# A change to a kernel

A Trainium2 kernel in Tile. Each change is traced through the code before it is run; then its result is given, and at the end why.

## The inputs

From the reference program:

~~~python
D_MODEL = 1024
BATCH = 1
SEQ = 1024
DEPTH = 2
DEC_BATCH = 8
DEC_SEQ = 4
PAST_LEN = 1024
PAGE_SIZE = 128
N_BRANCH = 4
BRANCH_W = D_MODEL // 2
POOL_WINDOWS = (2, 4, 8, 16)
POOL_GROUPS = len(POOL_WINDOWS)
POOL_GC = BRANCH_W // POOL_GROUPS
POOL_BUF = max(POOL_WINDOWS) - 1
SCONV_K = 3
CCONV_K = 31
HEAD_DK = 64
HEAD_DV = 2 * HEAD_DK
N_HEADS = BRANCH_W // HEAD_DV
ATTN_SCALE = HEAD_DK ** -0.5
ROPE_THETA = 10000.0
Q_BLOCK = 128
EPS = 1e-6
IN_SIZES = (BRANCH_W, 3 * BRANCH_W, 2 * BRANCH_W, N_HEADS * 2 * HEAD_DK, N_HEADS * 2 * HEAD_DK, N_HEADS * HEAD_DV, N_BRANCH * BRANCH_W, N_BRANCH * D_MODEL)
N_IN = sum(IN_SIZES)
kernel_name = 'hybrid_pool_conv_diffattn_step'
_drawn_inputs = setup_inputs
def setup_inputs(seed: int = 0) -> dict:
    key = jax.random.key(seed)
    ks = iter(jax.random.split(key, 32))
    def nrm(shape, sc):
        return jax.random.normal(next(ks), shape, jnp.float32) * sc
    n_pages = PAST_LEN // PAGE_SIZE
    n_used = DEC_BATCH * n_pages
    n_pool = n_used + n_used // 4
    page_table = jax.random.permutation(next(ks), n_pool)[:n_used].reshape(DEC_BATCH, n_pages).astype(jnp.int32)
    return {
        'x_prompt': nrm((BATCH, SEQ, D_MODEL), 1.0),
        'x_sample': nrm((DEC_BATCH, DEC_SEQ, D_MODEL), 1.0),
        'cache_k': nrm((DEPTH, n_pool, PAGE_SIZE, N_HEADS, 2, HEAD_DK), 1.0),
        'cache_v': nrm((DEPTH, n_pool, PAGE_SIZE, N_HEADS, HEAD_DV), 1.0),
        'page_table': page_table,
        'state_pool': nrm((DEPTH, DEC_BATCH, POOL_BUF, BRANCH_W), 1.0),
        'state_sconv': nrm((DEPTH, DEC_BATCH, SCONV_K - 1, BRANCH_W), 1.0),
        'state_cconv': nrm((DEPTH, DEC_BATCH, CCONV_K - 1, BRANCH_W), 0.5),
        'c_prompt': nrm((BATCH, D_MODEL), 1.0),
        'c_sample': nrm((DEC_BATCH, D_MODEL), 1.0),
        'w_ada': nrm((DEPTH, D_MODEL, 3 * D_MODEL), 0.5 * D_MODEL ** -0.5),
        'b_ada': nrm((DEPTH, 3 * D_MODEL), 0.01),
        'g_pre': 1.0 + nrm((DEPTH, D_MODEL), 0.05),
        'g_post': 1.0 + nrm((DEPTH, D_MODEL), 0.05),
        'w_in': nrm((DEPTH, D_MODEL, N_IN), D_MODEL ** -0.5),
        'w_pool': nrm((DEPTH, POOL_GROUPS, POOL_GC, POOL_GC), POOL_GC ** -0.5),
        'pool_scale': 1.0 + nrm((DEPTH, BRANCH_W), 0.1),
        'w_sconv': nrm((DEPTH, SCONV_K, BRANCH_W), SCONV_K ** -0.5),
        'w_cconv': nrm((DEPTH, CCONV_K, BRANCH_W), CCONV_K ** -0.5),
        'b_cconv': nrm((DEPTH, BRANCH_W), 0.01),
        'g_cnorm': 1.0 + nrm((DEPTH, BRANCH_W), 0.05),
        'b_cnorm': nrm((DEPTH, BRANCH_W), 0.01),
        'lambda_qk': nrm((DEPTH, 4, HEAD_DK), 0.1),
        'g_subln': 1.0 + nrm((DEPTH, HEAD_DV), 0.05),
        'w_branch': nrm((DEPTH, N_BRANCH, BRANCH_W, D_MODEL), BRANCH_W ** -0.5),
        'w_o': nrm((DEPTH, D_MODEL, D_MODEL), D_MODEL ** -0.5),
    }
def setup_inputs(seed=0):
    import zlib
    import numpy as np
    out = dict(_drawn_inputs(seed))
    spreads = {}
    factors = {'g_post': 2.696,
     'b_cconv': 8.0,
     'g_cnorm': 6.752,
     'b_cnorm': 59.437,
     'lambda_qk': 7.467,
     'g_subln': 6.191,
     'pool_scale': 4.757}
    for name, (base, spread) in spreads.items():
        noise = np.random.default_rng([zlib.crc32(name.encode()), seed]).standard_normal(out[name].shape)
        drawn = base * np.exp(spread * noise) if base else spread * noise
        out[name] = __import__('jax').numpy.asarray(drawn.astype(out[name].dtype))
    for name, factor in factors.items():
        out[name] = (out[name] * factor).astype(out[name].dtype)
    return out
~~~

## The kernel

This version passes the check below. Parts that the changes do not touch are left out, as marked.

~~~python
import math
from collections import deque
from contextlib import ExitStack
import concourse.bass as bass
import concourse.tile as tile
from concourse import mybir
from concourse._compat import with_exitstack
F32 = mybir.dt.float32
F32R = mybir.dt.float32r
BF16 = mybir.dt.bfloat16
I32 = mybir.dt.int32
AF = mybir.ActivationFunctionType
# ... lines 13 to 15 left out
D = 1024
SEQ = 1024
DEPTH = 2
NB = 8
NT = 4
NS = NB * NT
T = SEQ + NS
TB = T // 3
NPR = SEQ - 2 * TB
KC = D // P
HD = 64
NH = 4
PAST = 1024
PAGE = 128
NPG = PAST // PAGE
# ... lines 31 to 35 left out
O_A, O_B, O_C, O_HB = 0, 512, 1024, 1536
O_VAL, O_GL = 2048, 2560
O_Q, O_K, O_V = 3072, 3584, 4096
O_MG, O_MRG = 4608, 6656
BR_A, BR_B, BR_C, BR_D = 0, 1, 2, 3
MERGE_ORDER = (BR_A, BR_B, BR_D, BR_C)
def layer_units():
    at = lambda o, i: ("in", o + i * P)
    kvq = lambda h: [at(O_K, h), at(O_V, h), at(O_Q, h)]
    mgd = lambda h: at(O_MG + BR_D * 512, h)
    mgb = lambda c: at(O_MG + BR_B * 512, c)
    c_, h_, b_ = (lambda c, o=o: at(o, c) for o in (O_C, O_HB, O_B))
    gl = lambda c: [at(O_GL, c), at(O_VAL, c)]
# ... lines 49 to 62 left out
VEC = {}
# ... lines 64 to 69 left out
CST = {}
# ... lines 71 to 76 left out
def step_kernel(ctx, tc, xT, wst, wada, kc, vc, ptab, stp, sts, stc, cT, vecs, wpool, lamqk, cst, rope,
                y_o, k_o, v_o, pp_o, sp_o, cp_o, ps_o, ss_o, cs_o):
    nc = tc.nc
    ve, sc, gp, te, sp = nc.vector, nc.scalar, nc.gpsimd, nc.tensor, nc.sync
# ... lines 81 to 88 left out
    LEFT, RIGHT = "left", "right"
# ... lines 90 to 108 left out
    hv = const("hv", DEPTH, 14)
# ... lines 110 to 127 left out
    def cv(name, l, i=0, n=1):
        o, _ = VEC[name]
# ... lines 130 to 134 left out
    class Ring:
        def __init__(self, pool, nst, nhl):
            self.pool, self.nst, self.nhl = pool, nst, nhl
            self.q, self.fin, self.st, self.hl = [], [], {}, {}
            self.nd = self.ns = 0
        def add(self, src):
            self.q.append(src)
            self.fin.append(False)
            return len(self.q) - 1
        def pump(self, upto, eng=None):
            while True:
                while self.nd < min(len(self.q), self.ns + self.nst):
                    t = self.pool("wst", 1024, bufs=self.nst)
                    sp.dma_start(out=t, in_=self.q[self.nd])
                    self.st[self.nd] = t
                    self.nd += 1
                i = self.ns
                if i >= self.nd or i > upto or (i >= self.nhl and not self.fin[i - self.nhl]):
                    return
                st = self.st.pop(i)
                hi, lo = self.pool("whi", 1024, bufs=self.nhl), self.pool("wlo", 1024, bufs=self.nhl)
                sc.activation(out=R(hi), in_=st, func=AF.Copy)
                (eng or ve).tensor_tensor(out=R(lo), in0=st, in1=hi, op=ALU.subtract)
                self.hl[i] = (hi, lo)
                self.ns += 1
        def get(self, i, k=KC):
            assert i in self.hl, (i, self.ns, self.nd)
            return self.hl[i]
        def done(self, i, eng=None, ahead=2):
            self.fin[i] = True
            del self.hl[i]
# ... lines 166 to 175 stand in the diff
            pr.append((wh[:, k], xh[:, k, c0:c0 + n]))
            pr.append((wh[:, k], xl[:, k, c0:c0 + n]))
            pr.append((wl[:, k], xh[:, k, c0:c0 + n]))
        return pr
    side, fill, later, nxt = deque(), deque(), deque(), deque()
    def step_side(n=1):
        for _ in range(n):
            while side:
                try:
                    next(side[0])
# ... lines 186 to 191 stand in the diff
    def step_fill(n):
        for _ in range(n):
            if fill:
                fill.popleft()[1]()
    def drain_fill(tag=None):
        while fill and (tag is None or any(t == tag for t, _ in fill)):
            fill.popleft()[1]()
    def after_item():
        while later:
            later.popleft()()
        while nxt:
            later.append(nxt.popleft())
# ... lines 204 to 207 left out
        sc.activation(out=ct2, in_=ct, func=AF.Tanh, scale=0.5)
        ve.scalar_tensor_tensor(out=ct2, in0=ct2, scalar=1.0, in1=ct, op0=ALU.add, op1=ALU.mult)
        ve.tensor_scalar(out=ct2, in0=ct2, scalar1=0.5, scalar2=None, op0=ALU.mult)
        ve.tensor_copy(out=R(scs[:, :, 0:9]), in_=ct2)
        ve.tensor_tensor(out=R(scs[:, :, 9:18]), in0=ct2, in1=scs[:, :, 0:9], op=ALU.subtract)
    def ada_unit(ring, idx, kq, acc):
        hi, lo = ring.get(idx)
        for k2 in range(2):
            k = kq * 2 + k2
            for w in (hi, lo):
                te.matmul(out=acc[:18, :], lhsT=R(scs[:, k]), rhs=R(w[:, k2 * 512:(k2 + 1) * 512]),
                          start=k == 0 and w is hi, stop=k == 7 and w is lo)
        ring.done(idx, ahead=3)
    def ada_close(l, n, acc, m18):
        pb = ms(72).rearrange("p (a b) -> p a b", b=18)
        for j in range(4):
            sc.activation(out=m18, in_=acc[:18, j * P:(j + 1) * P], func=AF.Copy)
            te.transpose(out=pb[:, j], in_=m18, identity=ident[:18, :18])
        m = modT[l][:, 4 * n:4 * n + 4]
        sc.activation(out=adat, in_=pb[:, :, 9:18], func=AF.Copy)
        ve.tensor_tensor(out=m, in0=pb[:, :, 0:9], in1=adat, op=ALU.add)
        ve.tensor_tensor(out=m, in0=m, in1=cv("b_ada", l, 4 * n, 4).unsqueeze(2).to_broadcast([P, 4, 9]), op=ALU.add)
    def make_A(l):
        g = cv("g_pre", l, 0, 8).unsqueeze(2).to_broadcast([P, 8, 9])
        ve.scalar_tensor_tensor(out=Am, in0=modT[l][:, 8:16], scalar=1.0, in1=g, op0=ALU.add, op1=ALU.mult)
    def make_G(l):
        g = cv("g_post", l, 0, 8).unsqueeze(2).to_broadcast([P, 8, 9])
        ve.tensor_tensor(out=GG, in0=modT[l][:, 16:24], in1=g, op=ALU.mult)
# ... lines 236 to 242 left out
        pb = ms(n)
        te.matmul(out=pb, lhsT=ones, rhs=ssq, start=True, stop=True)
        sc.activation(out=out, in_=pb, func=AF.Sqrt, bias=epsc, scale=scale)
        ve.reciprocal(out=out, in_=out)
# ... lines 247 to 255 left out
    def norm_apply(l, b, x, t, rs, hh, hl):
        cl = slice(b * TB, (b + 1) * TB)
        n = npr(b)
        ve.tensor_tensor(out=t, in0=x, in1=rs.unsqueeze(1).to_broadcast([P, KC, TB]), op=ALU.mult)
# ... lines 260 to 262 left out
        for k in range(KC):
            ve.tensor_scalar(out=t[:, k, :n], in0=t[:, k, :n], scalar1=Am[:, k, 0:1], scalar2=modT[l][:, k, 0:1],
                             op0=ALU.mult, op1=ALU.add)
            if k % 4 == 3:
                s = slice(k - 3, k + 1)
                sc.activation(out=R(hh[:, s, cl]), in_=t[:, s], func=AF.Copy)
                ve.tensor_tensor(out=R(hl[:, s, cl]), in0=t[:, s], in1=hh[:, s, cl], op=ALU.subtract)
    def setup():
        sp.dma_start(out=vec, in_=vecs)
        sp.dma_start(out=pt, in_=ptab)
        gp.memset(ones, 1.0)
        gp.memset(epsc, EPS)
        ve.tensor_copy(out=identb, in_=ident)
        ve.tensor_copy(out=maskb, in_=cc("mask"))
        ve.tensor_copy(out=maskdb, in_=cc("maskdec", 64))
        ve.tensor_copy(out=R(shr), in_=cc("shift"))
    def setup_lambda(l, lq):
        lam_init = 0.8 - 0.6 * math.exp(-0.3 * l)
        sp.dma_start(out=lq, in_=lamqk[l].unsqueeze(0).to_broadcast([P, 4, HD]))
        ve.tensor_tensor(out=lq[:, 0:2], in0=lq[:, 0::2], in1=lq[:, 1::2], op=ALU.mult)
        ve.tensor_reduce(out=lamt[:, 0:2], in_=lq[:, 0:2], axis=AX.X, op=ALU.add)
        sc.activation(out=lamt[:, 2:4], in_=lamt[:, 0:2], func=AF.Exp)
        ve.tensor_tensor(out=lamt[:, 0:1], in0=lamt[:, 3:4], in1=lamt[:, 2:3], op=ALU.subtract)
        ve.tensor_scalar(out=nlam[l], in0=lamt[:, 0:1], scalar1=-lam_init, scalar2=None, op0=ALU.add)
# ... lines 287 to 289 left out
        for o, name, f, w in ((0, "pool_scale", 0.5, 4), (4, "g_cnorm", 0.5, 4), (8, "b_cnorm", 0.5, 4),
                              (12, "g_subln", 0.5 * (1.0 - lam_init), 1)):
            ve.tensor_scalar(out=hv[:, l, o:o + w], in0=cv(name, l, 0, w), scalar1=f, scalar2=None, op0=ALU.mult)
    ada_q, ada_tail = deque(), deque()
    def layer(l, pos, h, near, far):
        hh, hl, hpool = h
# ... lines 296 to 298 left out
        def drive(units, sides=1, fills=(0,), order=None):
            items = order or [(u, b) for u in range(len(units)) for b in range(3)]
            left = {u: 3 for u in range(len(units))}
            for n, (u, b) in enumerate(items):
                key, ev = units[u]
# ... lines 304 to 310 stand in the diff
                if left[u] == 0:
# ... lines 312 to 318 stand in the diff
        knew, qsv = ep("knew", NH, NS), ep("qsv", NH, NS)
        vnew, gds = ep("vnew", NH, P, rows=NS), ep("gds", NH, NS)
        wn, fin, sqd, qf, rsd = ep("wn", P), ep("fin", 64), ep("sqd", 64), ep("qf", 64), ep("rsd", 64)
        sqs = ep("sqs", 256)
        qp_ = Pool(f"qp{l}", near, reuse_waits="tile")
# ... lines 324 to 330 stand in the diff
            dh, dl = (kh, kl) if is_k else (qh, ql)
            st = {}
            def ev(b, pb):
                if b == 0:
                    t = qp_("rop", 4 * TB) if is_k or h else qp_("tbb", T)
                    st["t"] = t.rearrange("p (a b) -> p a b", b=TB)
                sw, rr = st["t"][:, 2 + b % (2 if is_k or h else 1)], st["t"][:, b % 2]
                c = slice(b * TB, (b + 1) * TB)
                for g in range(4):
                    sc.activation(out=sw[32 * (g ^ 1):32 * (g ^ 1) + 32], in_=pb[32 * g:32 * g + 32], func=AF.Copy)
                ve.tensor_tensor(out=rr, in0=pb, in1=cosT[:, c], op=ALU.mult)
                gp.tensor_tensor(out=sw, in0=sw, in1=sinT[:, c], op=ALU.mult)
                ve.tensor_tensor(out=rr, in0=rr, in1=sw, op=ALU.add)
                n = npr(b)
                cp = slice(b * TB, b * TB + n)
                sc.activation(out=R(dh[:, cp]), in_=rr[:, :n], func=AF.Copy)
                ve.tensor_tensor(out=R(dl[:, cp]), in0=rr[:, :n], in1=dh[:, cp], op=ALU.subtract)
                if is_k:
                    gp.dma_start(out=k_o[l, h, :, c], in_=rr)
                if b == 2:
                    sc.activation(out=(knew if is_k else qsv)[:, h], in_=rr[:, n:], func=AF.Copy)
            return ev
        def ev_v(h):
            st = {}
            def tr(t0, t1):
                def f():
                    vcm = st["t"]
# ... lines 358 to 363 left out
                    sc.activation(out=R(vh[:, t0:t1]), in_=pb[:, :n], func=AF.Copy)
                    ve.tensor_tensor(out=R(vl[:, t0:t1]), in0=pb[:, :n], in1=vh[:, t0:t1], op=ALU.subtract)
                    if t1 == 8:
                        sc.activation(out=vnew[:, h], in_=pb[:NS, 3], func=AF.Copy)
                        vdone[h] = True
                return f
            def ev(b, pb):
                if b == 0:
                    st["t"] = ep("ms", T)
                vcm = st["t"]
                c = slice(b * TB, (b + 1) * TB)
                sc.activation(out=vcm[:, c], in_=pb, func=AF.Copy)
                gp.dma_start(out=v_o[l, h, :, c], in_=vcm[:, c])
                nxt.append(tr((0, 2, 5)[b], (2, 5, 8)[b]))
# ... lines 378 to 383 stand in the diff
                if b == 2:
                    sc.activation(out=gds[:, h], in_=gd[:, SEQ:], func=AF.Copy)
            return ev
        def attn(h):
            E = [[ep(f"e{2 * i + j}", 1024) for j in range(2)] for i in range(2)]
            wt = [ep(f"e{4 + i}", 4, 256) for i in range(4)]
            od, msq = ep("od", 1056), ep("ms", T)
            def wtp(lo, k):
                return wt[2 * lo + k // 4][:, k % 4]
            def a_part(qb):
                n = (qb + 1) * P
                q0 = qb * P
                s = sml[:, qb % 4]
                S = [psS(f"s{j}", 1024) for j in range(2)]
                for j in range(2):
                    r = slice(64 * j, 64 * j + 64)
                    q1 = slice(q0, q0 + P)
                    for c0 in range(0, n, 512):
                        w = min(512, n - c0)
                        wp_ = max(w, 256)
                        out = S[j][:, c0:c0 + wp_]
                        ks = slice(c0, c0 + wp_)
                        gemm(out, [(qh[r, q1], kh[r, ks]), (qh[r, q1], kl[r, ks])], last=False)
# ... lines 407 to 412 stand in the diff
                for j in range(2):
                    sc.activation(out=E[qb % 2][j][:, :n], in_=S[j][:, :n], func=AF.Exp, bias=s[:, 2 + j:3 + j], scale=0.125,
                                  accum_out=s[:, 4 + j:5 + j])
                ve.reciprocal(out=s[:, 6:8], in_=s[:, 4:6])
                ve.tensor_scalar(out=s[:, 7:8], in0=s[:, 7:8], scalar1=nlam[l], scalar2=None, op0=ALU.mult)
                e0, e1 = E[qb % 2][0][:, :n], E[qb % 2][1][:, :n]
                ve.tensor_scalar(out=e0, in0=e0, scalar1=s[:, 6:7], scalar2=None, op0=ALU.mult)
                ve.scalar_tensor_tensor(out=e0, in0=e1, scalar=s[:, 7:8], in1=e0, op0=ALU.mult, op1=ALU.add)
            def t_part(qb):
                e0 = E[qb % 2][0]
                if qb % 2 == 0:
                    for lo in range(2):
                        gp.memset(wtp(lo, qb + 1)[:, 0:P], 0.0)
                c = slice((qb % 2) * P, (qb % 2) * P + P)
                for k0 in range(0, qb + 1, 4):
                    n = min(4, qb + 1 - k0)
                    pb = ms().rearrange("p (a b) -> p a b", b=P)
                    for k in range(n):
                        te.transpose(out=pb[:, k], in_=e0[:, (k0 + k) * P:(k0 + k + 1) * P], identity=ident)
                    hi, lo = wt[k0 // 4][:, :n, c], wt[2 + k0 // 4][:, :n, c]
                    sc.activation(out=R(hi), in_=pb[:, :n], func=AF.Copy)
                    ve.tensor_tensor(out=R(lo), in0=pb[:, :n], in1=hi, op=ALU.subtract)
            def pv(s):
                pb = ms(256)
                pr = []
                for k in range(2 * s + 2):
                    pr += [(vh[:, k], wtp(0, k)), (vh[:, k], wtp(1, k)), (vl[:, k], wtp(0, k))]
                gemm(pb, pr)
                sc.activation(out=od[:, s * 256:s * 256 + 256], in_=pb, func=AF.Copy)
                sc.activation(out=sqs, in_=pb, func=AF.Square)
            def stat(s):
# ... lines 444 to 460 stand in the diff
            for i in range(4):
# ... lines 462 to 480 stand in the diff
            def strided(t, rows, o, dims):
                f = t[rows]
# ... lines 483 to 489 stand in the diff
                for j in range(2):
                    r = slice(64 * j, 64 * j + 64)
                    src = qsv[r, 2 * p + i].rearrange("p (t b) -> p b t", b=NB)
                    dst = [strided(qp[i], r, x * 64 + j * 32, [[132, 8], [1, 4]]) for x in range(2)]
# ... lines 494 to 515 stand in the diff
            yield
# ... lines 517 to 522 stand in the diff
            osb = dsm[:, 768:1024]
            pr = [pt_[64 * x:64 * x + 64] for x in range(2)]
            for x in range(2):
                for hf in range(2):
                    c = slice(hf * 512, hf * 512 + 512)
                    pb = ms()
# ... lines 529 to 535 stand in the diff
                h = 2 * p + x
                gp.memset(qf, 0.0)
                for j in range(2):
# ... lines 539 to 544 left out
            for x in range(2):
# ... lines 546 to 548 left out
                sc.activation(out=pe[:, 1024:1056], in_=Sn, func=AF.Copy)
# ... lines 550 to 552 left out
                ve.reciprocal(out=s[:, 4:5], in_=s[:, 2:3])
                ve.tensor_tensor(out=s[:, 4:5], in0=s[:, 4:5], in1=lamrow[l][r], op=ALU.mult)
                ve.tensor_scalar(out=pe, in0=pe, scalar1=s[:, 4:5], scalar2=None, op0=ALU.mult)
# ... lines 556 to 563 stand in the diff
                pb = ms().rearrange("p (a b) -> p a b", b=64)
                idx = ident[64 * x:64 * x + 64, 64 * x:64 * x + 64]
                for i in range(8):
                    te.transpose(out=pb[:, i], in_=pr[x][:, i * P:(i + 1) * P], identity=idx)
                sc.activation(out=tmpd, in_=pb[:, :, 32:64], func=AF.Copy)
# ... lines 569 to 571 left out
                sc.activation(out=tmpd[:NS, 0], in_=pn[:, 32:64], func=AF.Copy)
                ve.tensor_tensor(out=wn[:NS, 32 * x:32 * x + 32], in0=pn[:, 0:32], in1=tmpd[:NS, 0], op=ALU.add)
            def pads(pg):
                w = qp[pg % 2]
                dst = [strided(w, slice(0, P), n * 64, [[32, 2], [132, 8], [1, 4]]) for n in range(2)]
                src = wd[:, :, pg].rearrange("p x (b q) -> p x b q", q=NT)
# ... lines 578 to 603 stand in the diff
            for x in range(2):
                te.matmul(out=pb[:, 32 * x:32 * x + 32], lhsT=osb[:, x * P:(x + 1) * P], rhs=cc("sel")[:, 32 * x:32 * x + 32],
                          start=x == 0, stop=x == 1, skip_group_check=True)
            sc.activation(out=fin, in_=pb, func=AF.Copy)
            sc.activation(out=sqd, in_=pb, func=AF.Square)
            yield
            rstd_of(sqd, rsd, 1.0 / P, 64)
            ve.tensor_tensor(out=fin, in0=fin, in1=rsd, op=ALU.mult)
            ve.scalar_tensor_tensor(out=fin, in0=fin, scalar=hv[:, l, 12:13],
# ... lines 613 to 619 left out
        def ev_bc(c):
            def ev(b, pb):
                if b == 0:
                    bt["u"] = qp_("rop", 4 * TB)[:, :1074]
                    gp.memset(bt["u"][:, 0:2], 0.0)
                    sp.dma_start(out=bt["u"][:, 1026:1042], in_=sts[l, :, c])
                for d_, s_ in ub_cols(b):
                    sc.activation(out=bt["u"][:, d_], in_=pb[:, s_], func=AF.Copy)
            return ev
        def ev_bh(c):
            def ev(b, pb):
                u = bt["u"]
                if b == 0:
                    bt["t"] = qp_("tbb", T)
# ... lines 634 to 655 left out
        def ev_gate_b(c):
            def ev(b, pb):
                th = qp_("bth", TB, bufs=2)
# ... lines 659 to 667 left out
        kvq = lambda h: [win(O_K, h, ev_rope(h, True)), win(O_V, h, ev_v(h)), win(O_Q, h, ev_rope(h, False))]
        mgd = lambda h: win(O_MG + BR_D * 512, h, ev_gate_d(h))
        mgb = lambda c: win(O_MG + BR_B * 512, c, ev_gate_b(c))
        uc_, uh, ub = (lambda c: win(O_C, c, ev_bc(c))), (lambda c: win(O_HB, c, ev_bh(c))), (lambda c: win(O_B, c, ev_bb(c)))
        psm["M"] = None
        drive(kvq(0), order=[(u, b) for b in range(2) for u in range(3)] + [(u, 2) for u in range(3)])
        side.append(attn(0))
        drive([mgd(0), uc_(0), uh(0), ub(0)])
        drain_side()
        drive(kvq(1))
        side.append(attn(1))
# ... lines 679 to 685 stand in the diff
        drain_side()
        drive(kvq(3))
        side.append(attn(3))
        drive([mgd(3), mgb(2), uc_(3), uh(3)])
# ... lines 690 to 696 stand in the diff
        sg = gpool("sg", T)
        def ev_gl(c):
# ... lines 699 to 703 left out
        def ev_val(c):
            st = {}
            def ev(b, pb):
                if b == 0:
                    drain_fill(c - 2)
                    st["u"] = cpool("uc", 1326)
                    gp.memset(st["u"][:, 0:30], 0.0)
                    sp.dma_start(out=st["u"][:, 1054:1294], in_=stc[l, :, c])
                u = st["u"]
# ... lines 713 to 721 left out
        def conv(c, u):
            w = lambda k: cv("w_cconv", l, c * 31 + k)
            st = {}
            def samples():
                a = st["a"] = cpool("acc", T)
# ... lines 727 to 733 left out
            def tap(k):
                def f():
                    a = st["a"][:, 0:SEQ]
# ... lines 737 to 740 left out
                    if k == 30:
                        gp.dma_start(out=csp[l, c], in_=st["a"])
                return f
            fill.append((c, samples))
            for k in range(31):
# ... lines 746 to 752 stand in the diff
        psm["S"] = None
        yp = Pool(f"yp{l}", near, reuse_waits="tile")
        yh, yl = yp("yh", 4, T), yp("yl", 4, T)
# ... lines 756 to 758 left out
        sp.dma_start(out=wps, in_=wpool[l])
        wps4 = wps.rearrange("p (g n) -> p g n", g=4)
        sc.activation(out=R(wph), in_=wps4, func=AF.Copy)
        ve.tensor_tensor(out=R(wpl), in0=wps4, in1=wph, op=ALU.subtract)
        u_a, ga, d32 = mx("ua", 1191), mx("ga", T), mx("d32", T)
        s_a = [mx("sa", 1191), mx("sb", 1191)]
        dh, dl = mx("dh", T), mx("dl", T)
# ... lines 766 to 771 left out
        def ev_a(c):
            def ev(b, pb):
                if b == 0:
                    gp.memset(u_a[:, 0:15], 0.0)
                    sp.dma_start(out=u_a[:, 1039:1159], in_=stp[l, :, c])
                n = npr(b)
                sc.activation(out=u_a[:, 15 + b * TB:15 + b * TB + n], in_=pb[:, :n], func=AF.Copy)
                if b == 2:
                    sc.activation(out=u_a[:, 1159:1191], in_=pb[:, n:], func=AF.Copy)
                    gp.dma_start(out=pp_o[l, :, c], in_=u_a[:, 1024:1039])
                    gp.dma_start(out=ps_o[l, :, c], in_=u_a[:, 1071:1191])
                    side.append(pool(c))
            return ev
        def pool(c):
            cur, lo = u_a, 0
            for m in range(c + 1):
                st = 1 << m
                nx = s_a[(c - m) % 2]
                lo += st
                a0 = 1039 + 8 * lo
                gp.tensor_tensor(out=nx[:, lo:1039], in0=cur[:, lo:1039], in1=cur[:, lo - st:1039 - st], op=ALU.add)
                gp.tensor_tensor(out=nx[:, a0:1191], in0=cur[:, a0:1191], in1=cur[:, a0 - 8 * st:1191 - 8 * st], op=ALU.add)
                cur = nx
            o_, _ = CST["ptab"]
            gp.tensor_tensor(out=cur[:, 15:30], in0=cur[:, 15:30], in1=cs[:, o_ + 15 * c:o_ + 15 * c + 15], op=ALU.mult)
            for (d0, d1), s0 in (((0, SEQ), 15), ((SEQ, T), 1159)):
                n = d1 - d0
                ve.scalar_tensor_tensor(out=d32[:, d0:d1], in0=cur[:, s0:s0 + n], scalar=1.0 / (2 << c), in1=u_a[:, s0:s0 + n],
# ... lines 800 to 806 stand in the diff
                cl = slice(b * TB, (b + 1) * TB)
                gemm(pb, [(wph[:, c], dh[:, cl]), (wph[:, c], dl[:, cl]), (wpl[:, c], dh[:, cl])])
                g = ga[:, cl]
                ve.scalar_tensor_tensor(out=g, in0=pb, scalar=hv[:, l, c:c + 1], in1=g, op0=ALU.mult, op1=ALU.mult)
                sc.activation(out=R(yh[:, c, cl]), in_=g, func=AF.Copy)
                ve.tensor_tensor(out=R(yl[:, c, cl]), in0=g, in1=yh[:, c, cl], op=ALU.subtract)
            yield
        mga = lambda c: win(O_MG + BR_A * 512, c, ev_gate_a(c))
        ua = lambda c: win(O_A, c, ev_a(c))
        def aa(c):
            drain_side()
            drive([mga(c), ua(c)], 1, FR)
        aa(0)
        drive(gl(2), 1, FR)
        aa(1)
        drive(gl(3), 1, FR)
# ... lines 823 to 826 left out
        while fill and fill[0][1].__name__ == "samples" or sum(t == 3 for t, _ in fill) == 32:
# ... lines 828 to 831 left out
        mg = mp("mg", KC, T)
        m18 = mp("m18", P, rows=18)
        lnp = None
        def ada_side():
            while ada_tail:
                ada_tail.popleft()()
            if ada_q:
# ... lines 839 to 843 left out
                if kq == 3:
                    ada_tail.append(lambda: ada_close(l_, n, acc, m18))
# ... lines 846 to 849 left out
        def reload(c, which):
            r = lnp("rld", T, bufs=2)
            sp.dma_start(out=r, in_=ysp[2 * l + which, c])
            sc.activation(out=R(yh[:, c]), in_=r, func=AF.Copy)
            ve.tensor_tensor(out=R(yl[:, c]), in0=r, in1=yh[:, c], op=ALU.subtract)
        def layernorm():
            for b in range(3):
                cl = slice(b * TB, (b + 1) * TB)
# ... lines 858 to 875 stand in the diff
                    sc.activation(out=t[:, c], in_=x[:, c], func=AF.Tanh, bias=hv[:, l, 8 + c:9 + c], scale=hv[:, l, 4 + c:5 + c])
                    ve.tensor_scalar(out=x[:, c], in0=x[:, c], scalar1=cv("g_cnorm", l, c), scalar2=cv("b_cnorm", l, c),
# ... lines 878 to 884 stand in the diff
                if b == 0:
                    st["x"] = lnp("rld", T, bufs=2)
                    sp.dma_start(out=st["x"], in_=csp[l, c])
                cl = slice(b * TB, (b + 1) * TB)
                th = lnp("ls1", TB) if b % 2 else lnp("ls2", TB)
                x = st["x"][:, cl]
# ... lines 891 to 893 left out
                sc.activation(out=R(yh[:, c, cl]), in_=x, func=AF.Copy)
                ve.tensor_tensor(out=R(yl[:, c, cl]), in0=x, in1=yh[:, c, cl], op=ALU.subtract)
            return ev
        split = {}
        def split_merged(d):
            if not split:
                split["h"], split["l"] = hpool("hh", KC, T), hpool("hl", KC, T)
            mh, ml = split["h"], split["l"]
            sc.activation(out=R(mh[:, d]), in_=mg[:, d], func=AF.Copy, scale=0.5)
            ve.scalar_tensor_tensor(out=R(ml[:, d]), in0=mg[:, d], scalar=0.5, in1=mh[:, d], op0=ALU.mult, op1=ALU.subtract)
        for mi, n in enumerate(MERGE_ORDER):
            if n == BR_C:
                drain_side()
                for c in range(4):
                    drive([win(O_MG + BR_C * 512, c, ev_gate_c(c))])
            if n == BR_D:
                side.append(layernorm())
            for dp in range(4):
                ths = [mp(f"th{x}", T) for x in range(2)]
                for x in range(2):
                    drive([win(O_MRG + n * D, 2 * dp + x, ev_mrg(ths[x]))], 1, FR)
                    ada_side()
                i = pos[("br", n, dp)]
                wh, wl = (w.rearrange("p (x k n) -> p x k n", x=2, k=4) for w in rmain.get(i))
# ... lines 918 to 951 left out
        last = l + 1 == DEPTH
# ... lines 953 to 956 left out
        for b in range(3):
            cl = slice(b * TB, (b + 1) * TB)
            n = npr(b)
            ob, xb = op("ob", KC, TB), op("xb", KC, TB)
            sp.dma_start(out=xb, in_=(xT if l == 0 else xmid)[b])
            sq, ssq, rs1 = op("sq", 2, TB), op("ssq", TB), op("rs1", 1, TB)
            for d in range(KC):
                i = pos[("wo", b, d)]
                wh, wl = weights(i)
                pb = mm()
                gemm(pb, three(wh, wl, mh, ml, KC, b * TB, TB))
                sc.activation(out=ob[:, d], in_=pb, func=AF.Copy)
# ... lines 969 to 974 left out
            ve.tensor_tensor(out=ob, in0=ob, in1=rs1[:, 0].unsqueeze(1).to_broadcast([P, KC, TB]), op=ALU.mult)
# ... lines 976 to 978 left out
            for d in range(KC):
                ve.scalar_tensor_tensor(out=xb[:, d, :n], in0=ob[:, d, :n], scalar=GG[:, d, 0:1], in1=xb[:, d, :n],
                                        op0=ALU.mult, op1=ALU.add)
            if not last:
# ... lines 983 to 989 left out
        op.close()
        psM.close()
# ... lines 992 to 998 stand in the diff
        ct, ct2 = su("ct", KC, 9), su("ct2", KC, 9)
        sp.dma_start(out=ct, in_=cT)
        sp.dma_start(out=cs, in_=cst)
# ... lines 1002 to 1006 left out
        xb0 = [su(f"x{b}", KC, TB) for b in range(3)]
        for b in range(3):
            sp.dma_start(out=xb0[b], in_=xT[b])
# ... lines 1010 to 1015 left out
        for l in range(DEPTH):
            po = {}
            for i_, u in enumerate(UNITS[:NU - NWO]):
                po[u] = rmain.add(wst[l, i_])
                if l == 0 and u[0] == "in" and u[1] >= O_MRG:
                    l_, n, kq = adas.pop(0)
                    ada_q.append((rmain.add(wada[l_, n, kq]), l_, n, kq))
# ... lines 1023 to 1025 left out
            pos.append(po)
# ... lines 1027 to 1044 left out
        sides = (LEFT, RIGHT)
# ... lines 1046 to 1056 left out
def _consts():
# ... lines 1058 to 1065 left out
    rr, cl = np.arange(64), np.arange(32)
# ... lines 1067 to 1069 left out
    for hl in range(2):
# ... lines 1071 to 1127 left out
def _unlayout(o):
    import numpy as np
    yt = o[0].transpose(0, 3, 2, 1).reshape(T, D)
# ... lines 1131 to 1141 left out
_INS = ["xT", "wst", "wada", "kc", "vc", "ptab", "stp", "sts", "stc", "cT", "vecs", "wpool", "lamqk", "cst", "rope"]
def kernel(**inputs):
    import numpy as _np
    import concourse.bacc as _bacc
    import concourse.tile as _tile
    from concourse import mybir as _mybir
    from concourse.bass_utils import run_bass_kernel_spmd as _run
# ... lines 1149 to 1151 left out
    for name in _INS:
        a = _np.ascontiguousarray(laid[name])
        arrays[f"in_{name}_dram"] = a
# ... lines 1155 to 1161 stand in the diff
~~~

## The check

Each version is built for the chip and then run in the instruction-level simulator with its race detector on. The run must end, and the outputs must be finite and agree with the reference within bounds. A version can fail by a data race, a semaphore race, a deadlock, NaN or inf, wrong values, a read of memory that it has not written, or a refusal by the build. The simulator fills memory that was never written with NaN and refuses most reads of bytes that still belong to an earlier tile. Tile gives a tile its slot at its first write; tiles of one tag take their slots in the order in which the code first writes them, while other ready work may be reordered; a deadlock over slots is found when the kernel is built.

## Change 1, to the kernel above

~~~diff
--- before.py
+++ after.py
@@ -166,10 +166,12 @@
             self.pump(i + ahead, eng)
     NST, NHL = 2, 3
     rmain = Ring(wp, NST, NHL)
-    def gemm(out, pairs, first=True, last=True):
+    def gemm(out, pairs, first=True, last=True, hook=None):
         n = len(pairs)
         for i, (lh, rh) in enumerate(pairs):
             te.matmul(out=out, lhsT=R(lh), rhs=R(rh), start=first and i == 0, stop=last and i == n - 1)
+            if hook and i % 8 == 7 and i < n - 1:
+                hook()
     def three(wh, wl, xh, xl, nk, c0, n):
         pr = []
         for k in range(nk):
@@ -186,6 +188,9 @@
                     break
                 except StopIteration:
                     side.popleft()
+    def skip(n):
+        for _ in range(n):
+            yield
     def drain_side():
         while side:
             step_side()
@@ -304,7 +309,7 @@
                 i = pos[key]
                 wh, wl = weights(i)
                 pb = mm()
-                gemm(pb, three(wh, wl, hh, hl, KC, b * TB, TB))
+                gemm(pb, three(wh, wl, hh, hl, KC, b * TB, TB), hook=step_side if sides else None)
                 left[u] -= 1
                 ev(b, pb)
                 after_item()
@@ -312,7 +317,8 @@
                     rmain.done(i)
                 elif order:
                     rmain.pump(i + 2)
-                step_side(sides)
+                if sides:
+                    step_side()
                 step_fill(fills[n % len(fills)])
         ep = Pool(f"ep{l}", near, reuse_waits="tile")
         psS = psm["S"] = Pool(f"psS{l}", space=bass.MemoryType.PSUM)
@@ -324,7 +330,7 @@
         cosT, sinT = qp_("cos", T), qp_("sin", T)
         qh, ql, kh, kl = (qp_(n, SEQ) for n in ("qh", "ql", "kh", "kl"))
         vh, vl = qp_("vh", 8, P), qp_("vl", 8, P)
-        gd = qp_("gd", T)
+        gdt = {}
         sp.dma_start(out=cosT, in_=rope[0])
         sp.dma_start(out=sinT, in_=rope[1])
         def ev_rope(h, is_k):
@@ -378,6 +384,9 @@
             return ev
         def ev_gate_d(h):
             def ev(b, pb):
+                if b == 0:
+                    gdt[h] = qp_("gd", T)
+                gd = gdt[h]
                 th = qp_("bth", TB, bufs=2)
                 sc.activation(out=th, in_=pb, func=AF.Tanh, scale=0.5)
                 ve.scalar_tensor_tensor(out=gd[:, b * TB:(b + 1) * TB], in0=th, scalar=1.0, in1=pb, op0=ALU.add, op1=ALU.mult)
@@ -407,6 +416,8 @@
                         if c0 + w == n:
                             te.matmul(out=S[j][:, q1], lhsT=identb, rhs=maskb, start=False, stop=False)
                         gemm(out, [(ql[r, q1], kh[r, ks])], first=False)
+                    if j == 0:
+                        yield
                 for j in range(2):
                     ve.tensor_reduce(out=s[:, j:j + 1], in_=S[j][:, :n], axis=AX.X, op=ALU.max)
                     ve.tensor_scalar(out=s[:, 2 + j:3 + j], in0=s[:, j:j + 1], scalar1=-0.125, scalar2=None, op0=ALU.mult)
@@ -444,17 +455,21 @@
                 pb = ms(256)
                 te.matmul(out=pb, lhsT=ones, rhs=sqs, start=True, stop=True)
                 ve.tensor_copy(out=msq[:, s * 256:s * 256 + 256], in_=pb)
-            a_part(0); yield
-            a_part(1); yield
-            t_part(0); a_part(2); yield
-            t_part(1); a_part(3); yield
-            pv(0); t_part(2); a_part(4); yield
-            stat(0); t_part(3); a_part(5); yield
-            pv(1); t_part(4); a_part(6); yield
-            stat(1); t_part(5); a_part(7); yield
-            pv(2); t_part(6); yield
-            stat(2); t_part(7); yield
-            pv(3); yield
+            for qb in range(10):
+                if qb >= 4 and qb % 2 == 0:
+                    pv(qb // 2 - 2)
+                if qb >= 5 and qb % 2 == 1:
+                    stat(qb // 2 - 2)
+                if qb >= 2:
+                    t_part(qb - 2)
+                    yield
+                if qb < 8:
+                    yield from a_part(qb)
+                    yield
+            yield
+            pv(3)
+            yield
+            yield
             stat(3)
             m, o = msq[:, :SEQ], od[:, :SEQ]
             sc.activation(out=m, in_=m, func=AF.Sqrt, bias=epsc, scale=1.0 / P)
@@ -462,19 +477,22 @@
                 c = slice(i * 256, i * 256 + 256)
                 ve.reciprocal(out=m[:, c], in_=m[:, c])
                 ve.tensor_tensor(out=o[:, c], in0=o[:, c], in1=m[:, c], op=ALU.mult)
-                ve.scalar_tensor_tensor(out=o[:, c], in0=o[:, c], scalar=hv[:, l, 12:13], in1=gd[:, c], op0=ALU.mult, op1=ALU.mult)
+                ve.scalar_tensor_tensor(out=o[:, c], in0=o[:, c], scalar=hv[:, l, 12:13], in1=gdt[h][:, c], op0=ALU.mult, op1=ALU.mult)
             gp.dma_start(out=ysp[2 * l + 1, h, :, 0:SEQ], in_=o)
         def decode(p):
             kst, khi, klo = ([ep(f"e{2 * j + i}", 1024) for i in range(2)] for j in range(3))
+            kst.append(ep("od", 1056)[:, 0:1024])
+            if p == 0:
+                kst.append(qp_("gd", T)[:, 0:1024])
             qp = [ep(f"e{6 + i}", NB, P) for i in range(2)]
             S = [psS(f"s{x}", 1024) for x in range(2)]
             def load(i, pages, cache):
                 for j, (b, pg) in enumerate(pages):
                     r = sp.value_load(pt[0:1, b * NPG + pg:b * NPG + pg + 1], min_val=0, max_val=NPOOL - 1)
-                    sp.dma_start(out=kst[i % 2][:, j * 256:(j + 1) * 256],
+                    sp.dma_start(out=kst[i % len(kst)][:, j * 256:(j + 1) * 256],
                                  in_=cache[l][bass.ds(r, 1), p].rearrange("a p n -> p (a n)"))
             def split(i):
-                st, hi, lo = kst[i % 2], khi[i % 2], klo[i % 2]
+                st, hi, lo = kst[i % len(kst)], khi[i % 2], klo[i % 2]
                 sc.activation(out=R(hi), in_=st, func=AF.Copy)
                 ve.tensor_tensor(out=R(lo), in0=st, in1=hi, op=ALU.subtract)
                 return hi, lo
@@ -483,7 +501,8 @@
                 return bass.AP(tensor=f.tensor, offset=f.offset + o, ap=[f.ap[0], *dims])
             ktile = [[(b, 4 * hf + j) for j in range(4)] for b in range(NB) for hf in range(2)]
             vtile = [[(4 * bh + j, pg) for j in range(4)] for pg in range(NPG) for bh in range(2)]
-            for i in range(2):
+            ns = len(kst)
+            for i in range(ns):
                 load(i, ktile[i], kc)
             for i in range(2):
                 gp.memset(qp[i], 0.0)
@@ -494,22 +513,26 @@
                     sc.activation(out=R(dst[0]), in_=src, func=AF.Copy)
                     ve.tensor_tensor(out=R(dst[1]), in0=src, in1=dst[0], op=ALU.subtract)
             yield
-            cur = split(0)
-            load(2, ktile[2], kc)
+            cur = {}
+            def ahead(i, tiles, cache):
+                if i < 16:
+                    cur[i] = split(i)
+                    if i + ns < 16:
+                        load(i + ns, tiles[i + ns], cache)
+            ahead(0, ktile, kc)
+            yield
+            ahead(1, ktile, kc)
+            yield
             yield
             for i in range(16):
                 b, hf = divmod(i, 2)
-                parts = [t.rearrange("p (g x n) -> p g x n", g=4, x=2) for t in cur]
-                if i + 1 < 16:
-                    cur = split(i + 1)
-                    if i + 3 < 16:
-                        load(i + 3, ktile[i + 3], kc)
+                parts = [t.rearrange("p (g x n) -> p g x n", g=4, x=2) for t in cur[i]]
                 for x in range(2):
                     for n, w in enumerate(parts):
                         te.matmul(out=S[x][:, hf * 512:hf * 512 + 512], lhsT=R(qp[x][:, b]), rhs=R(w[:, :, x]),
                                   start=b == 0 and n == 0, stop=b == NB - 1 and n == 1)
-                if i % 2:
-                    yield
+                ahead(i + 2, ktile, kc)
+                yield
             for x in range(2):
                 sc.activation(out=R(khi[x][64:128]), in_=S[x][64:128, :], func=AF.Copy)
                 sc.activation(out=kst[x][0:64], in_=S[x][0:64, :], func=AF.Copy)
@@ -517,6 +540,7 @@
             while not all(vdone[:2 * p + 3]):
                 yield
             pt_ = ep("od", 1056)
+            del kst[2]
             dsm = ep("ms", T)
             wd = dsm[:, 0:512].rearrange("p (x g n) -> p x g n", x=2, g=8)
             tmpd = dsm[:, 512:768].rearrange("p (g n) -> p g n", g=8)
@@ -529,7 +553,9 @@
                     te.matmul(out=pb, lhsT=R(shr[64:128]), rhs=R(khi[x][64:128, c]), start=True, stop=True)
                     ve.tensor_tensor(out=pr[x][:, c], in0=kst[x][0:64, c], in1=pb[:64], op=ALU.add)
             yield
-            for i in range(2):
+            ns = len(kst) + 1
+            kst.append(None)
+            for i in range(ns - 1):
                 load(i, vtile[i], vc)
             Sn_ = ms(64)
             for x in range(2):
@@ -556,8 +582,9 @@
             gp.memset(qp[0], 0.0)
             gp.memset(qp[1], 0.0)
             gp.memset(wn, 0.0)
-            cur = split(0)
-            load(2, vtile[2], vc)
+            ahead(0, vtile, vc)
+            yield
+            ahead(1, vtile, vc)
             yield
             yield
             for x in range(2):
@@ -578,26 +605,26 @@
                 sc.activation(out=R(dst[0]), in_=src, func=AF.Copy)
                 ve.tensor_tensor(out=R(dst[1]), in0=src, in1=dst[0], op=ALU.subtract)
                 return w
-            nw = pads(0)
+            kst[-1] = ep("od", 1056)[:, 0:1024]
+            load(ns - 1, vtile[ns - 1], vc)
+            nw = [pads(0), pads(1)]
+            yield
             yield
             O = psS("s0", 1024)[:, 0:256]
             te.matmul(out=O, lhsT=wn[:NS], rhs=vnew[:, 2 * p:2 * p + 2].rearrange("p a b -> p (a b)"), start=True, stop=False)
             for i in range(16):
                 pg, bh = divmod(i, 2)
-                parts, w = cur, nw
-                if i + 1 < 16:
-                    cur = split(i + 1)
-                    if i + 3 < 16:
-                        load(i + 3, vtile[i + 3], vc)
-                    if bh:
-                        nw = pads(pg + 1)
+                parts = cur[i]
+                w = nw[pg % 2]
                 for j in range(4):
                     b = 4 * bh + j
                     for n, v in enumerate(parts):
                         te.matmul(out=O, lhsT=R(w[:, b]), rhs=R(v[:, j * 256:(j + 1) * 256]), start=False,
                                   stop=i == 15 and j == 3 and n == 1)
-                if i % 2:
-                    yield
+                ahead(i + 2, vtile, vc)
+                if bh and pg + 2 < NPG:
+                    nw[pg % 2] = pads(pg + 2)
+                yield
             sc.activation(out=osb, in_=O, func=AF.Copy)
             yield
             pb = ms(64)
@@ -679,7 +706,7 @@
         drive([mgd(1), mgb(0), uc_(1), uh(1)])
         drain_side()
         side.append(decode(0))
-        drive(kvq(2) + [ub(1), mgb(1)], sides=2)
+        drive(kvq(2) + [ub(1), mgb(1)])
         drain_side()
         side.append(attn(2))
         drive([mgd(2), uc_(2), uh(2), ub(2)])
@@ -690,7 +717,7 @@
         drain_side()
         side.append(decode(1))
         vdone.append(True)
-        drive([ub(3), mgb(3)], sides=2)
+        drive([ub(3), mgb(3)])
         qp_.close()
         cpool = Pool(f"cp{l}", far, bufs=2, reuse_waits="tile")
         gpool = Pool(f"gp{l}", far, reuse_waits="tile")
@@ -746,7 +773,7 @@
                 fill.append((c, tap(k)))
         FR = (1, 2)
         gl = lambda c: [win(O_GL, c, ev_gl(c)), win(O_VAL, c, ev_val(c))]
-        drive(gl(0) + gl(1), 2, FR)
+        drive(gl(0) + gl(1), 1, FR)
         drain_side()
         ep.close()
         psS.close()
@@ -800,7 +827,7 @@
                                         op0=ALU.mult, op1=ALU.subtract)
             sc.activation(out=R(dh), in_=d32, func=AF.Copy)
             ve.tensor_tensor(out=R(dl), in0=d32, in1=dh, op=ALU.subtract)
-            for _ in range(min(3 + c, 5)):
+            for _ in range(3 * min(3 + c, 5)):
                 yield
             for b in range(3):
                 pb = ms(TB)
@@ -858,18 +885,16 @@
                 x, t = lnp("lx", 4, TB), lnp("lt", 4, TB)
                 s1, s2 = lnp("ls1", TB), lnp("ls2", TB)
                 sp.dma_start(out=x, in_=csp[l, :, :, cl].rearrange("c p n -> p c n"))
-                yield
-                yield
+                yield from skip(6)
                 ve.tensor_reduce(out=s1, in_=x.rearrange("p k n -> p n k"), axis=AX.X, op=ALU.add)
-                yield
+                yield from skip(3)
                 pb = ms(TB)
                 te.matmul(out=pb, lhsT=ones, rhs=s1, start=True, stop=True)
                 ve.scalar_tensor_tensor(out=x, in0=pb.unsqueeze(1).to_broadcast([P, 4, TB]), scalar=-1.0 / 512, in1=x,
                                         op0=ALU.mult, op1=ALU.add)
                 sc.activation(out=t, in_=x, func=AF.Square)
                 ve.tensor_reduce(out=s2, in_=t.rearrange("p k n -> p n k"), axis=AX.X, op=ALU.add)
-                yield
-                yield
+                yield from skip(6)
                 rstd_of(s2, s2, 1.0 / 512)
                 ve.tensor_tensor(out=x, in0=x, in1=s2.unsqueeze(1).to_broadcast([P, 4, TB]), op=ALU.mult)
                 for c in range(4):
@@ -878,7 +903,7 @@
                                      op0=ALU.mult, op1=ALU.add)
                 ve.scalar_tensor_tensor(out=x, in0=t, scalar=1.0, in1=x, op0=ALU.add, op1=ALU.mult)
                 gp.dma_start(out=csp[l, :, :, cl].rearrange("c p n -> p c n"), in_=x)
-                yield
+                yield from skip(3)
         def ev_gate_c(c):
             st = {}
             def ev(b, pb):
@@ -992,7 +1017,7 @@
         psm["M"] = None
         hpool.close()
         return None if last else nh
-    with tc.manual_schedule():
+    with tc.manual_schedule(engines={mybir.EngineType.SP}):
         h0 = Pool("h0", LEFT, reuse_waits="tile")
         h = (h0("hh", KC, T), h0("hl", KC, T), h0)
         su = Pool("su", LEFT, reuse_waits="tile")
@@ -1155,7 +1180,7 @@
         args.append(nc.dram_tensor(f"in_{name}_dram", a.shape, _mybir.dt.from_np(a.dtype), kind="ExternalInput").ap())
     for i, shape in enumerate(_OUT_SHAPES):
         args.append(nc.dram_tensor(f"out_{i}_dram", shape, F32, kind="ExternalOutput").ap())
-    with _tile.TileContext(nc) as tc:
+    with _tile.TileContext(nc, schedule_with_timeline_sim=True) as tc:
         step_kernel(tc, *args)
     r = _run(nc, [arrays], core_ids=[0])
     return _unlayout([r.results[0][f"out_{i}_dram"] for i in range(len(_OUT_SHAPES))])
~~~

### Trace

1. Hunks, in diff order.
- `gemm` gains `hook`, called after pairs 7 and 15 of 24.
- `skip(n)` yields n times.
- `drive` passes `hook=step_side if sides else None`, then calls `step_side()` once.
- `gd` becomes `gdt[h] = qp_("gd", T)`, one tile per head under one tag.
- `a_part` becomes a generator with a yield between S[0] and S[1]; the attention schedule becomes a loop.
- `decode`: `kst` gains an "od" tile, and for p == 0 a "gd" tile; `ahead` with dict `cur`; loads rotate over `len(kst)`; `pads` runs two pages ahead.
- `sides=2` call sites lose their argument; `pool` and `layernorm` yield three times as often.
- `manual_schedule(engines={SP})` and `schedule_with_timeline_sim=True`.

2. Hook and open groups. The main group on `pb = mm()` spans 24 matmuls, with side work emitted after i=7 and i=15; i=23 is excluded by `i < n - 1`. Could a side matmul with start clear the bits of `pb`? The Trainium skill's PSUM page says first_mm clears one 2 KiB bank on the written quadrants. PSUM tiles are padded to a bank and two live tiles never share one; side work uses `ms()` and `psS` tiles. `pb` is first written before the hook and is read only after the last pair. The bodies of `mm` and `ms` are left out. Side gemms get no hook, so no generator is re-entered. Closed on the printed lines.

3. Attention order by hand.
- qb=0 and 1: a_part only.
- qb=2: t_part(0), yield, a_part(2), which rewrites E[0] after t_part(0) read it.
- qb=4: pv(0), needing t_part(0) and (1), done at qb=2 and 3; then t_part(2), whose memset touches wtp block 3 after pv(0).
- qb=5: stat(0) reads `sqs` before pv(1) at qb=6.
- qb=8: pv(2) reads blocks 0..5, then t_part(6).
- qb=9: stat(2), t_part(7). Then pv(3) and stat(3).

`sqs` alternates pv and stat throughout. The yield in a_part stands after the c0 loop, so S[0]'s last gemm has closed with stop. `s` and S are locals of that generator call. No value is lost.

4. `gdt[h]`: who writes it before attn(h)'s closing read? Yields in attn: 8×2 from a_part, 8 from t_part, then 1, 1 and 2, giving 28; the tail runs on step 29. A drive gives 3 steps an item, so mgd(h), the first unit of that drive, has written b=0, 1 and 2 by step 9. The name is present and all 1056 columns are written before the tail. The next "gd" tile is first written after `drain_side()`, so the old tile's reads precede it in the code. `gds` is copied at b=2 from the local `gd`.

5. K phase of decode, p=0: kst = [e0, e1, od, gd], ns=4.
- Loads 0..3 fill the four.
- `ahead(0)`: split(0) into khi[0]/klo[0], then load(4) into kst[0]. `ahead(1)`: split(1), load(5) into kst[1].
- i=0: matmuls read cur[0], then `ahead(2)` splits kst[2] into khi[0] and loads 6.
- i=7: `ahead(9)` splits kst[1], loads 13 into kst[1].
- i=13: `ahead(15)` splits kst[3]; 19 is not loaded. i=14 and 15: nothing.

Every split follows its load, and the overwrite of khi[i%2] follows the matmuls on the same pair. p=1: kst = [e0, e1, od], ns=3; the last split is kst[15%3=0]. The S copy into `kst[x][0:64]` comes after all splits.

6. "od" under three names in decode. First tile: kst[2], last read by split(14). Second: `pt_`, created after; `del kst[2]` leaves [e0, e1, gd] for p=0 and [e0, e1] for p=1. Third: `kst[-1] = ep("od", 1056)` after the `for x` loop whose transposes read `pr[x]`. Does anything read `pr` later? The printed lines after it do not read `pr`; lines 613 to 619 are left out. Closed on the printed code.

7. V phase. p=0: ns = 3+1 = 4, `kst.append(None)`; loads 0, 1, 2 into e0, e1, gd. `ahead(0)` loads 4 into kst[0]; `ahead(1)` loads 5 into kst[1]. Is None ever touched? Slot 3 is named first by `load(ns - 1, ...)`, after the assignment. Its split is `ahead(3)` at i=1. p=1: ns=3, loads 0 and 1; `ahead(0)` loads 3 into kst[0], `ahead(1)` loads 4 into kst[1], then load 2 into od, split at i=0. `ns` is rebound in the frame that `ahead` closes over, so the modulus and the distance agree. All columns 0:1024 are written by four 256-column DMAs.

8. `pads`. nw = [pads(0), pads(1)] in qp[0], qp[1]. At i=1 both halves of page 0 have been used, then pads(2) rewrites qp[0]. At i=11 pads(7) rewrites qp[1] after page 5. At i=13 `pg + 2 < 8` fails. Correct pages at 0, middle and last.

9. "ms" tag during decode(0). v(2) writes `ep("ms", T)` while decode runs; `dsm` is created only after `while not all(vdone[:2 * p + 3])`. The third transpose of v(2) is item 6's, run one item later, so the loop ends inside the 15-item drive. decode(1) outlives `qp_.close()`: does it hold a qp_ tile? The "gd" buffer is taken only for p == 0, and decode(0) is drained before mgd(2) and long before the close. That guard closes it.

10. `pool` and `layernorm`. Yields triple as steps per item triple. aa calls `drain_side()` before u_a and ga are rewritten. layernorm has 3×18 = 54 yields against 72 steps in the BR_D phase, and `drain_side()` stands before BR_C reads csp. The end of the pool(3) drain is in left-out lines; the yield ratio is kept.

11. Freed scheduling. PE, ACT, DVE and Pool may now be reordered; SP keeps code order. The `sel` matmuls put two column ranges in one bank with `start=x == 0`: would reversing them matter? Yes, as start clears the whole bank's bits, but Tile keeps TensorE pairs in one bank in queue order. Slots: first writes of a tag stay in code order, and each new tile's predecessor is last used by earlier code, so the oldest pending instruction can always proceed; SP's FIFO of loads waits only for earlier splits. csp and ysp traffic runs from Pool DMAs to SP DMAs, across engines already; their declarations are left out. The value_load registers live on SP, still in order. The two builder options rest on unseen builder behaviour.

12. Legality and space: the added loads are fp32 DMAs into SBUF; no Pool operand is in PSUM; the aliased tiles add no tag and no bytes.

13. Weighing. No step ends in a failure. The riskiest new access is the V load into the third "od" tile, closed by its place after the `pr[x]` transposes and before `ahead(3)` or `ahead(2)`. Residual doubt sits in the freed schedule, as a slot deadlock or a race. The forecast is a pass.

Verdict before the run: it passes the check (chance of passing: 77 in 100).

### Result

The version passed the check.

## Why change 1 passed

A near version deadlocked:

~~~text
DeadlockException: Deadlock detected!
Tile gd_t_2630 (needed by I-2764, InstDMACopy from kernel.py::491) is waiting for a slot of tag 'gd' of pool 'qp0' (bufs=1); all of that tag's slots are held by gd_t_489.
If the tiles on a line above must be live at the same time, raise bufs= for their tag or give some of them another tag.
  line 1182, in kernel: with _tile.TileContext(nc) as tc:
~~~

From that version to this one:

~~~diff
--- before.py
+++ after.py
@@ -331,5 +331,5 @@
         qh, ql, kh, kl = (qp_(n, SEQ) for n in ("qh", "ql", "kh", "kl"))
         vh, vl = qp_("vh", 8, P), qp_("vl", 8, P)
-        gd = qp_("gd", T)
+        gdt = {}
         sp.dma_start(out=cosT, in_=rope[0])
         sp.dma_start(out=sinT, in_=rope[1])
@@ -343,8 +343,6 @@
                 sw, rr = st["t"][:, 2 + b % (2 if is_k or h else 1)], st["t"][:, b % 2]
                 c = slice(b * TB, (b + 1) * TB)
-                sc.activation(out=rr, in_=pb, func=AF.Copy)
-                halves = [t.rearrange("(a g p) n -> g a p n", a=2, g=2) for t in (sw, rr)]
-                for g in range(2):
-                    sc.dma_start(out=halves[0][g], in_=halves[1][1 - g])
+                for g in range(4):
+                    sc.activation(out=sw[32 * (g ^ 1):32 * (g ^ 1) + 32], in_=pb[32 * g:32 * g + 32], func=AF.Copy)
                 ve.tensor_tensor(out=rr, in0=pb, in1=cosT[:, c], op=ALU.mult)
                 gp.tensor_tensor(out=sw, in0=sw, in1=sinT[:, c], op=ALU.mult)
@@ -387,4 +385,7 @@
         def ev_gate_d(h):
             def ev(b, pb):
+                if b == 0:
+                    gdt[h] = qp_("gd", T)
+                gd = gdt[h]
                 th = qp_("bth", TB, bufs=2)
                 sc.activation(out=th, in_=pb, func=AF.Tanh, scale=0.5)
@@ -477,5 +478,5 @@
                 ve.reciprocal(out=m[:, c], in_=m[:, c])
                 ve.tensor_tensor(out=o[:, c], in0=o[:, c], in1=m[:, c], op=ALU.mult)
-                ve.scalar_tensor_tensor(out=o[:, c], in0=o[:, c], scalar=hv[:, l, 12:13], in1=gd[:, c], op0=ALU.mult, op1=ALU.mult)
+                ve.scalar_tensor_tensor(out=o[:, c], in0=o[:, c], scalar=hv[:, l, 12:13], in1=gdt[h][:, c], op0=ALU.mult, op1=ALU.mult)
             gp.dma_start(out=ysp[2 * l + 1, h, :, 0:SEQ], in_=o)
         def decode(p):
@@ -1017,5 +1018,5 @@
         hpool.close()
         return None if last else nh
-    with tc.manual_schedule():
+    with tc.manual_schedule(engines={mybir.EngineType.SP}):
         h0 = Pool("h0", LEFT, reuse_waits="tile")
         h = (h0("hh", KC, T), h0("hl", KC, T), h0)
@@ -1180,5 +1181,5 @@
     for i, shape in enumerate(_OUT_SHAPES):
         args.append(nc.dram_tensor(f"out_{i}_dram", shape, F32, kind="ExternalOutput").ap())
-    with _tile.TileContext(nc) as tc:
+    with _tile.TileContext(nc, schedule_with_timeline_sim=True) as tc:
         step_kernel(tc, *args)
     r = _run(nc, [arrays], core_ids=[0])
~~~

The easiest place to break is the "gd" buffer that `decode(0)` borrows with `kst.append(qp_("gd", T)[:, 0:1024])`. Tag "gd" has one slot, so the previous tile of that tag must have no use left later in the code that waits behind the new tile's load, as it does here through the sync queue kept in code order.

`gdt[h] = qp_("gd", T)`, taken at `b == 0` in `ev_gate_d`, ensures that. Head 1's tile is last read in attn(1)'s tail through `in1=gdt[h][:, c]`, and `drain_side()` stands before `side.append(decode(0))`. Head 2 takes a fresh tile in `drive([mgd(2), ...])`, after `decode(0)` has been drained.

The near version made one `gd = qp_("gd", T)` per layer. That tile is still written by `mgd(2)` and `mgd(3)` and read by their attentions, all coded after `decode(0)`. The message says gd_t_2630, needed by the DMA copy I-2764, waits for 'gd' (bufs=1) while gd_t_489 holds it. Likely the cycle closes through the sync queue: the page loads and the weight loads of `pump` are both `sp.dma_start`, so the weights for the gate units wait behind the stuck load.

The rule comes from the message: a second tile of a one-slot tag waits until the holder is released. The rope and scheduling edits are not needed to explain it; no run separates them.

The trace in hindsight. The forecast was right. Step 4 decided it: one tile per head, with the old tile's reads before the next tile's first write; step 11 generalised that to the slots.

Step 4 is false in a count: "then 1, 1 and 2, giving 28; the tail runs on step 29". Three yields follow the loop, so 16 + 8 + 3 = 27 and the tail runs on step 28; the conclusion stands, since the gate columns are written by step 9.

Step 11 is too narrow where it says "SP's FIFO of loads waits only for earlier splits": `load(ns - 1, vtile[ns - 1], vc)` is the first write of the third "od" tile and waits for the transposes that read `pr[x]`, and the first K loads wait for the last attention's uses of its own tiles. All of those stand earlier in the code, so its conclusion holds.

Steps 2, 6, 10 and 11 rested partly on left-out lines, and step 11 on unseen builder behaviour. The result settles step 13's doubt over a slot deadlock or a race under the freed schedule, for the check; it settles nothing about a chip.

To carry over. When a change borrows a one-slot tag for a second tile, check that the current holder has no access later in the code than the borrower. A tile made once per layer and reused by later heads fails that, while one made per head can pass.
